# A change to a kernel

A Trainium2 kernel in raw Bass. Each change is traced through the code before it is run; then its result is given, and at the end why.

## The inputs

From the reference program:

~~~python
D_MODEL = 1024
BATCH = 1
SEQ = 512
DEPTH = 1
DEC_BATCH = 8
DEC_SEQ = 4
PAST_LEN = 1024
PAGE_SIZE = 128
GLA_HEADS = 4
GLA_DK = 64
GLA_DV = 128
GLA_GATE_RANK = 16
GLA_TAU = 16.0
GLA_CHUNK = 16
GLA_WIDTH = GLA_HEADS * GLA_DV
NSA_HEADS = 8
NSA_KV_GROUPS = 2
NSA_REP = NSA_HEADS // NSA_KV_GROUPS
NSA_DH = 64
NSA_WIDTH = NSA_HEADS * NSA_DH
KV_WIDTH = NSA_KV_GROUPS * NSA_DH
CMP_STRIDE = 16
CMP_LEN = 2 * CMP_STRIDE
SEL_BLOCK = 64
SEL_PER = SEL_BLOCK // CMP_STRIDE
SEL_TOP_N = 16
WINDOW = 512
Q_BLOCK = 64
D_FF = 2816
CONV_W = 3
RMS_EPS = 1e-6
BIG = 1e30
IN_SIZES = (GLA_HEADS * GLA_DK, GLA_HEADS * GLA_DK, GLA_WIDTH, GLA_GATE_RANK, GLA_WIDTH,
            NSA_WIDTH, KV_WIDTH, KV_WIDTH, KV_WIDTH, KV_WIDTH, KV_WIDTH, KV_WIDTH, 3 * NSA_HEADS)
D_IN = sum(IN_SIZES)
kernel_name = "hymba_gla_nsa_convffn_step"
~~~

The reference program's inputs, by name, type and shape:

~~~text
x_prompt: float32 [1, 512, 1024]
x_sample: float32 [8, 4, 1024]
cache_kv: float32 [1, 80, 128, 4, 2, 64]
cache_win: float32 [1, 8, 512, 2, 2, 64]
state_gla: float32 [1, 8, 4, 64, 128]
state_conv: float32 [1, 8, 2, 2816]
page_table: int32 [8, 8]
c_prompt: float32 [1, 1024]
c_sample: float32 [8, 1024]
norm1: float32 [1, 1024]
norm2: float32 [1, 1024]
w_ada: float32 [1, 1024, 6144]
b_ada: float32 [1, 6144]
w_in: float32 [1, 1024, 2856]
w_gla_a: float32 [1, 16, 256]
b_gla_a: float32 [1, 256]
gla_norm: float32 [1, 512]
q_norm: float32 [1, 64]
kc_norm: float32 [1, 64]
ks_norm: float32 [1, 64]
kw_norm: float32 [1, 64]
w_ck: float32 [1, 32, 64, 64]
w_cv: float32 [1, 32, 64, 64]
nsa_norm: float32 [1, 512]
w_out: float32 [1, 1024, 1024]
w_up: float32 [1, 1024, 2816]
w_gate: float32 [1, 1024, 2816]
conv_w: float32 [1, 3, 2816]
conv_b: float32 [1, 2816]
w_down: float32 [1, 2816, 1024]
~~~

## The kernel

This version passes the check below. Parts that the changes do not touch are left out, as marked.

~~~python
import math
from contextlib import ExitStack
import numpy as np
import concourse.bass as bass
from concourse import mybir
F32 = mybir.dt.float32
I32 = mybir.dt.int32
F32R = mybir.dt.float32r
ALU = mybir.AluOpType
ACT = mybir.ActivationFunctionType
AX = mybir.AxisListType
P = 128
D = 1024
KD = D // P
SEQ = 512
NB = 8
TS = 4
# ... lines 18 to 21 left out
TOK = SEQ + NS
# ... lines 23 to 25 left out
ROWS = [P] * QT + [NS]
# ... lines 27 to 33 left out
G = 2
R = 4
# ... lines 36 to 46 left out
SEQS = 1 + NB
# ... lines 48 to 50 left out
C_GQ, C_GV, C_GA, C_GR, C_NQ, C_KC, C_END = 0, 512, 1024, 1040, 1552, 2064, 2856
Z_GV, Z_Q, Z_KC, Z_VC, Z_KS, Z_VS, Z_KW, Z_VW, Z_NG = 0, 512, 1024, 1152, 1280, 1408, 1536, 1664, 1792
ZW = Z_NG + 3 * G * R
PTW = 1664
STREAM = ([("a", n) for n in range(4)]
          + [("w", C_GA, 528), ("w", 0, 512), ("w", C_GV, 512),
# ... lines 57 to 62 stand in the diff
    for n, item in enumerate(STREAM):
        if item[0] == "a":
            continue
        c0, width = item[1], item[2]
        if c0 == 0:
            units += [("f", n, ("gqk", j), P * j, P) for j in range(4)]
        elif c0 == C_GA:
            units += [("f", n, ("gr", j), 16 + P * j, P) for j in range(4)] + [("g", n, ("ga", 0), 0, 16)]
        else:
            z = 0 if c0 == C_GV else Z_Q + c0 - C_NQ
            units += [("t", n, (z, t), 0, width) for t in range(TILES)]
    return units
LATE = 176
UNITS = projection_units()
EARLY = 14
def constant_columns():
    at, cols = 0, {}
    for name, width in (("ident", P), ("eps", 1), ("fold", BAND), ("tri", P), ("tri16", P), ("stri", NS), ("stri16", NS),
# ... lines 81 to 83 left out
        cols[name] = (at, at + width)
        at += width
    return cols, at
# ... lines 87 to 129 left out
class Steps:
    def __init__(self, eng, sem):
        self.eng, self.sem, self.base, self.n, self.i, self.per = eng, sem, 0, 0, None, 0
    def mark(self, ins):
        ins.then_inc(self.sem, 1)
        self.n += 1
    def settle(self):
        at = self.base + self.n
        self.eng.wait_ge(self.sem, at if self.i is None else self.i * self.per + at)
    def link(self, ins):
        self.mark(ins)
        self.settle()
# ... lines 142 to 146 left out
def hybrid_layer(nc, A, out, cst):
    scr_gate = nc.dram_tensor("scr_gate", (SPT, G * R, TS, 3, TURNS), F32, kind="Internal").ap()
    with ExitStack() as ctx:
        def sb(name, shape, dt=F32):
            return ctx.enter_context(nc.sbuf_tensor(name, shape, dt))
        def sem(name):
            return ctx.enter_context(nc.semaphore(name))
        ctx.enter_context(nc.allow_non_contiguous_dma(reason="small gathers of gates and scalars"))
        twin = [ctx.enter_context(nc.psum_tensor(f"bank{n}", [P, 2, 512], F32)) for n in ("01", "23", "47", "56")]
        bank = [twin[n][:, h, :] for n, h in ((0, 0), (0, 1), (1, 0), (1, 1), (2, 0), (3, 0), (3, 1), (2, 1))]
# ... lines 157 to 167 left out
        with ExitStack() as scope:
            feat, ring, z, gr, qk, room, cs = [scope.enter_context(nc.sbuf_tensor(n, sh, F32)) for n, sh in shapes.items()]
# ... lines 170 to 175 left out
        mod = sb("mod", [P, 6 * KD, SEQS])
        gain = sb("gain", [P, KD, SEQS])
        cols = sb("cols", [P, 74])
# ... lines 179 to 199 left out
        def spread(ap, n):
            return ap.unsqueeze(len(ap.shape)).to_broadcast(list(ap.shape) + [n])
# ... lines 202 to 209 left out
        cond, cexp = at(0, P, rows=SEQS * KD), at(1024, P, rows=SEQS * KD)
# ... lines 211 to 290 left out
        feat_f, qk_f = feat[:, :, :].rearrange("p a b -> p (a b)"), qk[:, :, :].rearrange("p a b -> p (a b)")
# ... lines 292 to 297 left out
                return u_low[0][c], u_high[0][c]
            return u_low[1][0][:, 0:b - a], u_high[1][0][:, 0:b - a]
        def down_tile(s, k):
            c = k // KD
            low, high = down_part(s, c)
            w = slice((k - PARTS[c][0]) * P, (k - PARTS[c][0] + 1) * P)
            return low[:, w], high[:, w]
        ld_cond, ld_rows, ld_const, ld_consts, ld_x, ld_frows, ld_small = map(
            sem, ("ld_cond", "ld_rows", "ld_const", "ld_consts", "ld_x", "ld_frows", "ld_small"))
        ld_place = [sem(f"ld_place{n}") for n in range(4)]
        cols_t, cols_ok, cexp_ok, csil_ok, cT_t, cT_ok, conv_t, conv_ok = map(
            sem, ("cols_t", "cols_ok", "cexp_ok", "csil_ok", "cT_t", "cT_ok", "conv_t", "conv_ok"))
        ada_out, ada_row, ada_t, mod_ok = map(sem, ("ada_out", "ada_row", "ada_t", "mod_ok"))
        rstd_ok, xn_ok, xn_t, feat_ok, fe_ok, ld_x0 = map(sem, ("rstd_ok", "xn_ok", "xn_t", "feat_ok", "fe_ok", "ld_x0"))
        unit_out, unit_act, unit_dve, samp_out, samp_ok, sr_out, sr_ok = map(
            sem, ("unit_out", "unit_act", "unit_dve", "samp_out", "samp_ok", "sr_out", "sr_ok"))
        qsq_ok, qss_ok, qrs_ok, qn_ok, q_t, qT_ok, k_t, kT_ok, kv_ok = map(
            sem, ("qsq_ok", "qss_ok", "qrs_ok", "qn_ok", "q_t", "qT_ok", "k_t", "kT_ok", "kv_ok"))
        gexp_ok, gate_ok = map(sem, ("gexp_ok", "gate_ok"))
        la_out, la_ok, lal_ok, lag_ok, b_out, dl_ok, ex_ok, glaq_ok = map(
            sem, ("la_out", "la_ok", "lal_ok", "lag_ok", "b_out", "dl_ok", "ex_ok", "glaq_ok"))
        dec_ok, keyc_ok, att_out, att_ok, o_out, o_ok = map(
            sem, ("dec_ok", "keyc_ok", "att_out", "att_ok", "o_out", "o_ok"))
        ld_s0, vm_ok, sg_out, sg_ok = map(sem, ("ld_s0", "vm_ok", "sg_out", "sg_ok"))
        gla_over, ld_wk, ld_wv = map(sem, ("gla_over", "ld_wk", "ld_wv"))
        st, st_y = sem("st"), sem("st_y")
        st_gla, st_gate = sem("st_gla"), sem("st_gate")
        cmp_pe, cmp_dve, cmp_act = map(sem, ("cmp_pe", "cmp_dve", "cmp_act"))
        cs_out, cs_ok, ce_ok, cp_ok, cpt_out, cpt_ok = map(
            sem, ("cs_out", "cs_ok", "ce_ok", "cp_ok", "cpt_out", "cpt_ok"))
        hb_free, hb_ok, s_out, s_ok, e_ok, f_ok, t_out, ta_ok, td_ok = map(
            sem, ("hb_free", "hb_ok", "s_out", "s_ok", "e_ok", "f_ok", "t_out", "ta_ok", "td_ok"))
        pv_out, op_out, osq_ok, ov_ok, ss_out, orr_ok, mg_t = map(
            sem, ("pv_out", "op_out", "osq_ok", "ov_ok", "ss_out", "orr_ok", "mg_t"))
        ld_k = [[sem(f"ld_k{n}{h}") for h in range(2)] for n in range(2)]
        ld_v, v_free, dt_out, dt_act, dt_dve, dq_ok = map(sem, ("ld_v", "v_free", "dt_out", "dt_act", "dt_dve", "dq_ok"))
        da_pe, da_dve, da_act = map(sem, ("da_pe", "da_dve", "da_act"))
        ld_g, mx_act, mx_t, mx_ok = map(sem, ("ld_g", "mx_act", "mx_t", "mx_ok"))
        mgs_ok, mxq_ok = map(sem, ("mgs_ok", "mxq_ok"))
        gs_ok, init_ok = sem("gs_ok"), sem("init_ok")
        ld_w = [sem(f"ld_w{k}") for k in range(2)]
        ld_u = [[sem(f"ld_u{k}{j}") for j in range(2)] for k in range(2)]
        ld_d = [[sem(f"ld_d{k}{c}") for c in range(3)] for k in range(2)]
        w_high_ok, w_split, u_high_ok, u_split, d_high_ok, d_split = map(
            sem, ("w_high_ok", "w_split", "u_high_ok", "u_split", "d_high_ok", "d_split"))
        fh_ok, fl_ok, ah_ok, al_ok = map(sem, ("fh_ok", "fl_ok", "ah_ok", "al_ok"))
        y_ok, res_ok, a_ok = [[sem(f"{n}_ok{k}") for k in range(2)] for n in ("y", "res", "a")]
        y_out, yt_out = map(sem, ("y_out", "yt_out"))
        u_out, cv_ok, cvd_ok, gel_ok = map(sem, ("u_out", "cv_ok", "cvd_ok", "gel_ok"))
        ut_t, ut_ok = sem("ut_t"), sem("ut_ok")
        dve_steps, act_steps = sem("dve_steps"), sem("act_steps")
        ATT = [(r, br, t, g) for r in range(R) for br in range(2) for t in range(QT) for g in range(G)]
# ... lines 350 to 359 left out
        for n, item in enumerate(STREAM):
            mine = [u for u in UNITS if u[1] == n]
            done_a, done_u = done_a + (item[0] == "a"), done_u + len(mine)
            DONE.append((ada_out, done_a) if not mine else (sr_out, 4) if item[1] == 0 else (sr_out, 2) if item[1] == C_GA
                        else (unit_out, done_u - (mine[0][0] == "t")))
        ROWED = [STREAM.index(w) for w in (("w", 0, 512), ("w", C_GA, 528), ("w", C_GV, 512), ("w", C_NQ, 512), ("w", C_KC, 512),
# ... lines 366 to 373 left out
        def w_in_high(n, k):
# ... lines 375 to 377 left out
                return z[:, k, 1024:1536] if k < 5 else cs[:, EC + 2048 + (k - 5) * 512:EC + 2048 + (k - 4) * 512]
            if n == SPLIT[2]:
                return ring[:, 0, k * 512:(k + 1) * 512]
            return at(14000, KD, STREAM[n][2])[:, k, :]
        def w_in_raw(n, k):
# ... lines 383 to 389 stand in the diff
            return bank[(4 if m < 4 else 2 if m < 10 else 5) + m % 2]
        def ada_rows(m):
            if m >= 10:
                return zf[:, 6400 + (m - 10) * 512:6400 + (m - 9) * 512]
            return arow[(0 if m < 4 else 2 if m < 8 else 4) + m % 2]
        def stream_slot(n):
            p = PLACE[n]
            if p == 4:
                return at(14000, KD * 512)
            if p == 5:
                return at(6144, KD * 512)
            if p == 6:
                return zf[:, 2304:2304 + KD * 512]
            return ring[:, p, :] if p < 2 else zf[:, (p - 2) * SLOT:(p - 1) * SLOT]
# ... lines 404 to 410 stand in the diff
        def unit_home(unit):
            kind, _, (name, j), _, width = unit
            if kind == "t":
                return z[0:ROWS[j], j, name:name + width]
            return {"gqk": gqk[:, j, 0:SEQ], "ga": gaT[:, 0:SEQ], "gr": gr[:, j, 0:SEQ]}[name]
        PIECES = 7 * SPT
        def piece_home(p):
# ... lines 418 to 420 left out
            half = slice(w // 3 * 512, (w // 3 + 1) * 512)
            blocks = slice(w // 3 * 32, (w // 3 + 1) * 32)
            return dTs[:, s, half] if w % 3 == 2 else dTc[w % 3][:, :, s, blocks]
# ... lines 424 to 435 left out
            return bank[X_BANK[k]][:, 0:SEQ] if k < KD else bank[X_BANK[k]][:, P:P + KD * NS]
        def behind(eng, s, n):
            if n > 0:
                eng.wait_ge(s, n)
        block = ctx.enter_context(nc.Block())
        @block.sync
        def _(sp):
            sp.dma_start(cond[0:KD, :], A["c_prompt"].rearrange("s (k p) -> (s k) p", p=P)).then_inc(ld_cond, 16)
            sp.dma_start(cond[KD:SEQS * KD, :], A["c_sample"].rearrange("s (k p) -> (s k) p", p=P)).then_inc(ld_cond, 16)
            sp.dma_start(cs[:, 0:FIRST], cst[:, 0:FIRST]).then_inc(ld_const, 16)
            for name, first, n in (("norm1", 0, 8), ("norm2", 8, 8), ("b_ada", 16, 48), ("gla_norm", 66, 4)):
                sp.dma_start(rows[first:first + n, :],
                             A[name].rearrange("l (k p) -> (l k) p", p=P)).then_inc(ld_rows, 16)
            for name, row in (("kc_norm", 64), ("q_norm", 65)):
                for g in range(G):
                    sp.dma_start(rows[row:row + 1, g * DH:(g + 1) * DH], A[name]).then_inc(ld_rows, 16)
            nsa_rows = A["nsa_norm"].rearrange("l (g r d) -> (l r) g d", g=G, r=R)
            for g in range(G):
                sp.dma_start(rows[70:74, g * DH:(g + 1) * DH], nsa_rows[:, g, :]).then_inc(ld_rows, 16)
            w_ada = A["w_ada"].rearrange("l (k p) n -> (l p) k n", p=P)
            w_in = A["w_in"].rearrange("l (k p) n -> (l p) k n", p=P)
            def load_block_weights():
                for kv, name, ld in ((1, "w_cv", ld_wv), (0, "w_ck", ld_wk)):
                    halves = A[name][0].rearrange("(h j) d e -> h d j e", h=2)
# ... lines 460 to 462 left out
            for n, item in enumerate(STREAM):
                former = [m for m in range(n) if PLACE[m] == PLACE[n]]
                if former and PLACE[n] < 5:
                    sp.wait_ge(*DONE[former[-1]])
                if PLACE[n] == 4:
                    sp.wait_ge(xn_ok, TILES)
                if item == ("a", 7):
                    sp.wait_ge(unit_out, 23)
                if item == ("a", 9):
                    sp.wait_ge(*KC2_DONE)
                    load_block_weights()
                if item == ("a", 10):
# ... lines 475 to 483 stand in the diff
                    sp.dma_start(frows[0:16, :],
                                 A["state_conv"].rearrange("l b k f -> (l b k) f")).then_inc(ld_frows, 16)
                    sp.dma_start(frows[16:19, :], A["conv_w"][0]).then_inc(ld_frows, 16)
                    sp.dma_start(frows[19:20, :], A["conv_b"]).then_inc(ld_frows, 16)
                    sp.dma_start(wga[:, :], A["w_gla_a"][0]).then_inc(ld_small, 16)
                    sp.dma_start(bga[:, :], A["b_gla_a"]).then_inc(ld_small, 16)
                    for j, name in enumerate(("ks_norm", "kw_norm")):
                        sp.dma_start(kgain[:, j, :], A[name][0].partition_broadcast(P)).then_inc(ld_small, 16)
                    sp.dma_start(table[:, :],
                                 A["page_table"].rearrange("b n -> (b n)").unsqueeze(0)).then_inc(ld_small, 16)
                    sp.dma_start(cs[:, FIRST:EC], cst[:, FIRST:EC]).then_inc(ld_consts, 16)
            sp.wait_ge(ld_small, 80)
            cache = A["cache_kv"].rearrange("l n p a g d -> (l n) p (a g d)")
            window = A["cache_win"].rearrange("l b (t p) a g d -> (l b) p t (a g d)", p=P)
            def page_numbers(b):
                return [sp.value_load(table[0:1, b * PAGES + n:b * PAGES + n + 1],
                                      min_val=0, max_val=A["cache_kv"].shape[1] - 1) for n in range(PAGES)]
# ... lines 501 to 522 left out
            sp.dma_start(xt, A["x_prompt"].rearrange("b (t p) d -> (b p) t d", p=P)).then_inc(ld_x, 16)
            sp.dma_start(xst, A["x_sample"].rearrange("b t d -> (b t) d")).then_inc(ld_x, 16)
            sp.wait_ge(da_pe, 10 * (TURNS - 1) + 2)
            for n in range(KD):
                s = n % 2
                if n == 4:
                    sp.wait_ge(y_out, 1)
                    for m in (10, 11):
                        at_ = STREAM.index(("a", m))
                        sp.dma_start(stream_slot(at_).rearrange("p (k n) -> p k n", k=KD),
                                     w_ada[:, :, m * 512:(m + 1) * 512]).then_inc(ld_frows, 16)
# ... lines 534 to 549 left out
            w_down = A["w_down"][0].rearrange("(k p) n -> p k n", p=P)
            y_p, y_s = out[0].rearrange("b (t p) d -> (b p) t d", p=P), out[1].rearrange("b t d -> (b t) d")
            def load_down(n):
                for c, (k0, k1) in enumerate(PARTS):
# ... lines 554 to 559 left out
                    sp.dma_start(down_part(n % 2, c)[0].rearrange("p (k n) -> p k n", n=P),
                                 w_down[:, k0:k1, n * P:(n + 1) * P]).then_inc(ld_d[n % 2][c], 16)
            def store_result(n):
                sp.wait_ge(res_ok[n % 2], 2 * (n // 2) + 2)
                col = slice(n * P, (n + 1) * P)
# ... lines 565 to 572 left out
                if n + 2 < KD:
                    load_down(n + 2)
                store_result(n)
            sp.wait_ge(st, 16 * 12)
            sp.wait_ge(st_y, 16 * (2 + 2 * KD))
            sp.wait_ge(st_gla, 32)
            sp.wait_ge(st_gate, 16 * NB)
            sp.wait_ge(ld_g, 16)
            for s in (ld_cond, ld_const):
                sp.wait_ge(s, 16)
            sp.wait_ge(ld_consts, 32)
        @block.gpsimd
        def _(pool):
            kv_p, kv_s, win_p, win_s = out[2], out[3], out[4], out[5]
            pool.dma_start(x[:, 0:QT, :], A["x_prompt"].rearrange("b (t p) d -> (b p) t d", p=P)).then_inc(ld_x0, 16)
            pool.dma_start(x[0:NS, QT, :], A["x_sample"].rearrange("b t d -> (b t) d")).then_inc(ld_x0, 16)
            pool.wait_ge(feat_ok, 6)
            pool.dma_start(win_s[0, :, 0:WIN - TS].rearrange("b k a g d -> b (k a g d)"),
                           A["cache_win"][0, :, TS:WIN].rearrange("b k a g d -> b (k a g d)")).then_inc(st, 16)
# ... lines 592 to 598 left out
            pool.wait_ge(ld_consts, 16)
# ... lines 600 to 615 left out
            pool.wait_ge(ld_consts, 32)
# ... lines 617 to 621 left out
            for b in range(NB):
                pool.dma_start(scr_gate[b % SPT, :, :, :, b // SPT].rearrange("h t j -> t j h"),
                               gates[b * TS:(b + 1) * TS, QT, :].rearrange("t (j h) -> t j h", j=3)).then_inc(st_gate, 16)
# ... lines 625 to 630 left out
            for b in range(NB):
                pool.dma_start(win_s[0, b, WIN - TS:WIN].rearrange("t a g d -> t (a g d)"),
                               z[b * TS:(b + 1) * TS, QT, Z_KW:Z_NG]).then_inc(st, 16)
# ... lines 634 to 660 left out
            def square_sum(n):
                pool.wait_ge(mx_act, TILES + 4 + n)
                pool.tensor_tensor(hacc, hsq[0] if n == 1 else hacc, hsq[n % 2], ALU.add).then_inc(vm_ok, 1)
# ... lines 664 to 680 left out
            src, dst = per_seq(hT[:, :, SEQ:TOK]), per_seq(feat[:, :, SEQ:TOK])
            pool.tensor_tensor(dst, src, spread(gain[:, :, 1:SEQS], TS), ALU.mult).then_inc(vm_ok, 1)
            pool.wait_ge(mx_act, TILES + 4 + KD)
            pool.wait_ge(vm_ok, NB + KD - 1)
            pool.tensor_tensor(feat[:, :, SEQ:TOK], feat[:, :, SEQ:TOK], among(hrs[:, SEQ:TOK], KD), ALU.mult).then_inc(vm_ok, 1)
            pool.wait_ge(vm_ok, NB + KD)
            pool.tensor_tensor(dst, dst, spread(mod[:, 3 * KD:4 * KD, 1:SEQS], TS), ALU.add).then_inc(vm_ok, 1)
# ... lines 688 to 695 left out
        def _(pe):
            def flip(dst, src, n=P):
                return pe.transpose(dst, src, ident[0:n, 0:n])
            pe.wait_ge(ld_const, 16)
            pe.wait_ge(ld_rows, 16 * 10)
            flip(bank[0][:, 0:74], rows, 74).then_inc(cols_t, 1)
            pe.wait_ge(csil_ok, 1)
# ... lines 703 to 712 stand in the diff
            def norm_transposes(turn):
                pe.wait_ge(xn_ok, TILES * (turn + 1))
                norm_columns(turn, 0, 5)
                for k in range(KD):
                    last = flip(bank[6][:, k * NS:(k + 1) * NS], xn[0:NS, QT, k * P:(k + 1) * P], NS)
                last.then_inc(xn_t, 1)
            def ada_group(m):
                n = STREAM.index(("a", m))
                pe.wait_ge(*loaded(n))
                w = stream_slot(n)[:, 0:KD * 512].rearrange("p (k n) -> p k n", k=KD)
                if m == 4:
                    pe.wait_ge(unit_act, EARLY // 2)
                    pe.wait_ge(unit_dve, EARLY // 2)
                if m >= 2:
                    pe.wait_ge(mod_ok, m - 1)
                for k in range(KD):
                    band = slice((k % 4) * BAND, (k % 4 + 1) * BAND)
                    last = pe.matmul(ada_bank(m)[band, :], cT[:, k, :], w[:, k, :],
                                     start=(k < 4), stop=(k >= 4), skip_group_check=True)
                last.then_inc(ada_out, 1)
            def ada_flip(m):
                pe.wait_ge(ada_row, m + 1)
                for e in range(4):
                    last = pe.matmul(ada_bank(m)[:, e * SEQS:(e + 1) * SEQS], ada_rows(m)[:, e * P:(e + 1) * P],
                                     const("fold")[:, 0:SEQS], start=True, stop=True)
                last.then_inc(ada_t, 1)
            def unit_product(u):
                kind, n, dst, c0, width = UNITS[u]
                pe.wait_ge(*loaded(n))
                item = STREAM[n]
                w = stream_slot(n)[:, 0:KD * item[2]].rearrange("p (k n) -> p k n", k=KD)
                if u >= 4:
                    pe.wait_ge(unit_act if u % 2 == 0 else unit_dve, (u - 4) // 2 + 1 if u < EARLY else u // 2)
                b = unit_bank(u)
                if kind == "t" and dst[1] == QT:
                    r = ROWED.index(n)
                    pe.wait_ge(sr_ok, ROW_NTH[r])
                    last = pe.matmul(b[0:NS, 0:width], const("fold"), row_home(r)[:, 0:width], start=True, stop=True)
                elif kind == "g":
                    pe.wait_ge(sr_ok, BAND_NTH)
                    last = pe.matmul(b[0:width, :], const("fold")[:, 0:width], garow, start=True, stop=True)
                elif kind == "t":
                    i, rows_ = SPLIT.index(n), slice(dst[1] * P, (dst[1] + 1) * P)
                    out_ = b[:, 0:width]
                    def low_weights(stop):
                        pe.wait_ge(u_split, i + 1)
                        for k in range(KD):
                            ins = pe.matmul(out_, rounded(qk[:, k, rows_]), rounded(w_in_raw(n, k)),
                                            start=False, stop=(stop and k == KD - 1))
                        return ins
                    def low_features(stop):
                        for k in range(KD):
                            pe.wait_ge(fl_ok, k + 1)
                            ins = pe.matmul(out_, rounded(feat[:, k, rows_]), rounded(w_in_high(n, k)),
                                            start=False, stop=(stop and k == KD - 1))
                        return ins
                    for k in range(KD):
                        pe.wait_ge(fh_ok, k + 1)
                        pe.wait_ge(u_high_ok, KD // 2 * i + k // 2 + 1)
                        pe.matmul(out_, rounded(qk[:, k, rows_]), rounded(w_in_high(n, k)), start=(k == 0), stop=False)
                    if i == 0:
                        low_weights(False)
                        last = low_features(True)
                    else:
                        low_features(False)
                        last = low_weights(True)
                else:
                    for k in range(KD):
# ... lines 781 to 786 stand in the diff
                pe.wait_ge(*loaded(n))
                w = stream_slot(n)[:, 0:KD * item[2]].rearrange("p (k n) -> p k n", k=KD)
                c0 = 16 if item[1] == C_GA else 0
                if c0:
                    for k in range(KD):
                        pe.matmul(bank[6][0:16, 0:NS], w[:, k, 0:16], feat[:, k, SEQ:TOK], start=(k == 0), stop=(k == KD - 1))
                for k in range(KD):
                    band = slice((k % 4) * BAND, (k % 4 + 1) * BAND)
                    last = pe.matmul(bank[ROW_BANK[r]][band, 0:item[2] - c0], feat[:, k, SEQ:TOK], w[:, k, c0:item[2]],
                                     start=(k < 4), stop=(k >= 4), skip_group_check=True)
                last.then_inc(sr_out, 1)
            def gate_rows():
                n = ROWED[1]
                w = stream_slot(n)[:, 0:KD * 528].rearrange("p (k n) -> p k n", k=KD)
                for k in range(KD):
                    band = slice((k % 4) * BAND, (k % 4 + 1) * BAND)
                    last = pe.matmul(bank[4][band, :], w[:, k, 0:BAND], feat[:, k, 0:SEQ],
                                     start=(k < 4), stop=(k >= 4), skip_group_check=True)
                last.then_inc(sr_out, 1)
            def sample_columns(r):
                pe.wait_ge(sr_ok, ROW_NTH[r])
                for j in range(4):
                    dst = bank[7][:, j * NS:(j + 1) * NS] if r == 0 else bank[6][:, (j + 1) * NS:(j + 2) * NS]
                    last = pe.matmul(dst, row_home(r)[:, j * P:(j + 1) * P], const("fold"), start=True, stop=True)
                last.then_inc(samp_out, 1)
            pe.wait_ge(cT_ok, 1)
            ada_group(0)
# ... lines 814 to 828 stand in the diff
                        last = flip(bank[7][:, f * 20:(f + 1) * 20], frows[:, f * P:(f + 1) * P], 20)
                    last.then_inc(conv_t, 1)
                if u == 1:
                    gate_rows()
                if u == 3:
                    pe.wait_ge(feat_ok, 6)
                    pe.wait_ge(mod_ok, 4)
# ... lines 836 to 850 left out
            pe.wait_ge(mod_ok, 4)
            pe.wait_ge(ld_small, 80)
            pe.wait_ge(samp_ok, 2)
            pe.wait_ge(ld_consts, 16)
            pe.wait_ge(sr_ok, 5)
            for t in range(TILES):
                dst = bank[4 + t // 2][0:ROWS[t], (t % 2) * 256:(t % 2 + 1) * 256]
# ... lines 858 to 878 left out
            for step in range(2 * QT):
# ... lines 880 to 895 left out
                if step == 4:
                    pe.wait_ge(mod_ok, 6)
# ... lines 898 to 901 left out
                for hh in range(2):
                    part, head = slice(hh * DK, (hh + 1) * DK), 2 * p + hh
                    v = z[:, t, head * DV:(head + 1) * DV]
                    dst = bank[6 + hh][:, 0:P]
# ... lines 906 to 944 left out
            for half in range(2):
                pe.wait_ge(vm_ok, NB // 2 * (half + 1))
# ... lines 947 to 955 left out
            pe.wait_ge(mod_ok, 8)
# ... lines 957 to 990 left out
            pe.wait_ge(mod_ok, 9)
# ... lines 992 to 1000 left out
            pe.wait_ge(ld_consts, 32)
# ... lines 1002 to 1059 left out
            pe.wait_ge(mod_ok, 10)
# ... lines 1061 to 1116 left out
            def sample_turn(u, following):
# ... lines 1118 to 1165 left out
                if not following:
                    pe.wait_ge(ld_x, 32)
# ... lines 1168 to 1302 left out
            pe.wait_ge(mod_ok, 12)
            for n in range(1, FT):
                s = n % 2
                behind(pe, a_ok[s], n // 2)
                for j in range(2):
                    pe.wait_ge(u_split, US + 2 * n + j + 1)
                    for half in halves:
                        for k in range(KD):
                            w = slice(k * P, (k + 1) * P)
                            last = split_product(span[2 * s + j][:, half], u_high[s][j][:, w], u_low[s][j][:, w],
                                                 qk[:, k, half], feat[:, k, half], k == 0, k == KD - 1)
# ... lines 1314 to 1324 left out
            result_flips(KD - 1)
        @block.scalar
        def _(act_eng):
            a = act_eng
            steps = Steps(a, act_steps)
            def root(dst, src, scale):
                steps.link(a.activation(dst, src, ACT.Ln, bias=eps[0:src.shape[0]], scale=scale))
                return a.activation(dst, dst, ACT.Exp, scale=-0.5)
            a.wait_ge(ld_cond, 32)
            a.activation(cexp, cond, ACT.Exp, scale=-1.0).then_inc(cexp_ok, 1)
            a.wait_ge(ld_const, 16)
            def norm_roots(turn):
                for t in range(TILES):
                    m = ROWS[t]
                    steps.link(a.activation(junk[0:m], x[0:m, t, :], ACT.Square, accum_out=nss[0:m, t:t + 1]))
# ... lines 1340 to 1347 stand in the diff
            a.wait_ge(ld_x0, 32)
            a.wait_ge(init_ok, 1)
            norm_roots(0)
            norm(0)
            def unit_out_of_bank(n):
                home = unit_home(UNITS[n])
                a.wait_ge(unit_out, n + 1)
                a.activation(home, unit_bank(n)[0:home.shape[0], 0:home.shape[-1]], ACT.Copy).then_inc(unit_act, 1)
            def sample_rows_out(r):
                n = STREAM[ROWED[r]][2] - (16 if r == 1 else 0)
                a.wait_ge(sr_out, ROW_NTH[r])
                a.activation(row_home(r)[:, 0:n], bank[ROW_BANK[r]][:, 0:n], ACT.Copy).then_inc(sr_ok, 1)
            def weights_high(i):
                n = SPLIT[i]
                a.wait_ge(*loaded(n))
# ... lines 1363 to 1366 left out
            for n in range(0, EARLY, 2):
                unit_out_of_bank(n)
                if n == 2:
# ... lines 1370 to 1372 left out
                    for k in range(KD):
                        a.wait_ge(*normed(0, k))
                        a.activation(rounded(qk[:, k, 0:SEQ]), feat[:, k, 0:SEQ], ACT.Copy).then_inc(fh_ok, 1)
# ... lines 1376 to 1418 left out
            for step in range(2 * QT):
# ... lines 1420 to 1426 left out
                if step == 4:
                    sample_rows_out(5)
                    a.wait_ge(unit_out, 23)
# ... lines 1430 to 1474 left out
            def ada_row_out(m):
                a.wait_ge(ada_out, m + 1)
                a.activation(ada_rows(m), ada_bank(m)[:, :], ACT.Copy).then_inc(ada_row, 1)
# ... lines 1478 to 1515 left out
            def rounded_features(first, last):
                for k in range(first, min(last, KD)):
                    a.wait_ge(mx_ok, k + 1)
                    a.activation(rounded(qk[:, k, 0:SEQ]), feat[:, k, 0:SEQ], ACT.Copy).then_inc(fh_ok, 1)
                if last > KD:
                    a.wait_ge(mx_ok, KD + 2)
                    a.activation(rounded(qk[:, :, SEQ:TOK]), feat[:, :, SEQ:TOK], ACT.Copy).then_inc(fh_ok, 1)
# ... lines 1523 to 1591 left out
            for k in range(KD):
                if k == 2:
                    a.wait_ge(vm_ok, NB + KD + 1)
                    a.activation(rounded(qk[:, :, SEQ:TOK]), feat[:, :, SEQ:TOK], ACT.Copy).then_inc(fh_ok, 1)
                a.wait_ge(feat_ok, 6 + k + 1)
                a.activation(rounded(qk[:, k, 0:SEQ]), feat[:, k, 0:SEQ], ACT.Identity, bias=mod[:, 3 * KD + k, 0:1]).then_inc(fh_ok, 1)
# ... lines 1598 to 1636 left out
        @block.vector
        def _(v):
            steps = Steps(v, dve_steps)
            link = steps.link
            v.memset(nss[:, :], 1.0)
            steps.mark(v.memset(cT[:, :, :], 0.0))
            v.memset(gss[:, :, :], 1.0)
            v.memset(sq[:, :, :], 1.0).then_inc(init_ok, 1)
            v.wait_ge(ld_cond, 32)
            v.wait_ge(cexp_ok, 1)
            link(v.tensor_scalar(cexp, cexp, 1.0, None, ALU.add))
            link(v.reciprocal(cexp, cexp))
            v.tensor_tensor(cexp, cexp, cond, ALU.mult).then_inc(csil_ok, 1)
            v.wait_ge(cols_t, 1)
            link(v.tensor_copy(cols[:, :], bank[0][:, 0:74]))
            v.tensor_scalar(qgain[:, 0:1], cols[:, 65:66], -DH ** -0.5, None, ALU.mult).then_inc(cols_ok, 1)
            v.wait_ge(cT_t, 1)
            v.tensor_copy(cT[:, :, 0:SEQS],
                          bank[1][:, 0:KD * SEQS].rearrange("p (s k) -> p k s", k=KD)).then_inc(cT_ok, 1)
            def norm_rows(turn):
                v.wait_ge(rstd_ok, turn + 1)
# ... lines 1658 to 1698 stand in the diff
                    v.wait_ge(conv_t, 1)
                    v.tensor_copy(conv[:, :, :], bank[7][:, 0:FT * 20].rearrange("p (f c) -> p f c", c=20)).then_inc(conv_ok, 1)
                if n == 3:
                    v.wait_ge(samp_out, 1)
                    v.tensor_copy(gaT[:, SEQ:TOK], bank[6][0:16, 0:NS])
# ... lines 1704 to 1706 left out
                    for p in range(2):
                        steps.mark(v.tensor_scalar(silu[p], silu[p], 1.0, None, ALU.add))
# ... lines 1709 to 1712 left out
                    for h in range(H):
                        v.scalar_tensor_tensor(out=gr[:, h, :], in0=gr[:, h, :], scalar=cols[:, 66 + h:67 + h],
                                               in1=silu[h // 2][:, h % 2, :], op0=ALU.mult, op1=ALU.mult)
                if n == 7:
                    v.wait_ge(unit_out, 9)
                    v.wait_ge(sr_out, BAND_NTH)
                    for k in range(KD):
                        v.wait_ge(fh_ok, k + 1)
                        v.tensor_tensor(rounded(feat[:, k, 0:SEQ]), feat[:, k, 0:SEQ], high_part(qk[:, k, 0:SEQ]),
# ... lines 1722 to 1769 left out
            v.wait_ge(ld_consts, 16)
# ... lines 1771 to 1773 left out
            for step in range(2 * QT):
# ... lines 1775 to 1788 left out
                else:
                    link(v.tensor_scalar(utmp, U, efac[:, p, t:t + 1], None, ALU.mult))
                    v.scalar_tensor_tensor(out=S[:, p, :], in0=S[:, p, :], scalar=ebl[:, p, t:t + 1], in1=utmp,
                                           op0=ALU.mult, op1=ALU.add).then_inc(o_ok, 1)
# ... lines 1793 to 1803 left out
            def square_sums(job, out_, rows_, *shape):
# ... lines 1805 to 1809 left out
                v.tensor_reduce(out_, src, AX.X, ALU.add).then_inc(qss_ok, 1)
# ... lines 1811 to 1823 left out
            for t in range(TILES):
                m = ROWS[t]
                src = z[0:m, t, Z_Q:Z_KC].rearrange("p (g r d) -> p g r d", g=G, r=R)
                dst = qn[t][0:m].rearrange("p (r g d) -> p g r d", g=G, r=R)
                rs = sq[0:m, t, 0:8].rearrange("p (g r) -> p g r", g=G)
                v.tensor_tensor(dst, src, spread(rs, DH), ALU.mult).then_inc(qn_ok, 1)
# ... lines 1830 to 1835 left out
            for half in range(2):
                v.wait_ge(sg_out, 4 + half)
# ... lines 1838 to 1850 left out
            v.wait_ge(ld_small, 80)
# ... lines 1852 to 1896 left out
            v.wait_ge(ld_consts, 32)
# ... lines 1898 to 1904 left out
            v.tensor_tensor(every, spread(cmn, 32), every, ALU.subtract).then_inc(cs_ok, 1)
            def block_weights():
# ... lines 1907 to 1913 left out
                v.tensor_tensor(every, every, spread(crs, 32), ALU.mult).then_inc(cp_ok, 1)
            def biased(n):
                for u in (2 * n, 2 * n + 1):
# ... lines 1917 to 1922 left out
                    v.tensor_tensor_reduce(sc[u % 8][:, 0:w], bank[u % 4][:, 0:w], hb[:, 2 * r + g, SEQ - w:SEQ], 1.0, 3e38,
                                           ALU.add, ALU.min, smn[:, u % 8:u % 8 + 1]).then_inc(s_ok, 1)
            def gated(n):
                r, br, t, _ = ATT[2 * n]
# ... lines 1927 to 1959 left out
            for k, n in enumerate((2, 3, 5, 6)):
                v.wait_ge(mg_t, k + 1)
                v.tensor_tensor(feat[:, k, 0:SEQ], bank[n][:, :], gr[:, k, 0:SEQ], ALU.mult).then_inc(mx_ok, 1)
            v.wait_ge(orr_ok, 1)
            v.wait_ge(ov_ok, R)
            for r in range(R):
                v.tensor_tensor(feat[:, H + r, 0:SEQ], feat[:, H + r, 0:SEQ], orr, ALU.mult).then_inc(mx_ok, 1)
# ... lines 1967 to 1988 left out
            def sample_turn(u, following):
# ... lines 1990 to 1992 left out
                v.tensor_tensor(dwin[:, 0:WIN], bank[7][0:PR, :], const("wbias", PR), ALU.add).then_inc(da_dve, 1)
# ... lines 1994 to 2007 left out
                v.tensor_tensor_reduce(pc, bank[4][0:PR, 0:NCS], const("dcbias", PR)[:, 0:NCS], 1.0, 3e38,
                                       ALU.add, ALU.min, dsm[:, 0:1]).then_inc(da_dve, 1)
# ... lines 2010 to 2053 left out
                v.scalar_tensor_tensor(out=o, in0=bank[7][0:PR, 2 * P:3 * P],
                                       scalar=mine[:, 0:1].rearrange("p a b -> p (a b)"), in1=o,
                                       op0=ALU.mult, op1=ALU.add).then_inc(da_dve, 1)
# ... lines 2057 to 2061 left out
            def sample_rest(turn):
                v.wait_ge(fh_ok, FH + (9 if turn == 0 else 9 + 3))
# ... lines 2064 to 2072 left out
            v.tensor_tensor(sqs, feat[:, H:KD, SEQ:TOK], feat[:, H:KD, SEQ:TOK], ALU.mult).then_inc(mxq_ok, 1)
            link(v.tensor_tensor(feat[:, H:KD, SEQ:TOK], feat[:, H:KD, SEQ:TOK], spread(cols[:, 66 + H:66 + KD], NS), ALU.mult))
            v.wait_ge(mx_act, TILES + 3)
            v.tensor_tensor(feat[:, H:KD, SEQ:TOK], feat[:, H:KD, SEQ:TOK], among(ors, R), ALU.mult).then_inc(mx_ok, 2)
            def residual(first, n):
# ... lines 2078 to 2085 left out
                v.tensor_tensor(hT[:, n, SEQ:TOK], hT[:, n, SEQ:TOK], stmp[first], ALU.add).then_inc(y_ok[s], 1)
# ... lines 2087 to 2095 left out
            for k in range(KD):
                v.scalar_tensor_tensor(out=feat[:, k, 0:SEQ], in0=hT[:, k, 0:SEQ], scalar=gain[:, k, 0:1], in1=hrs[:, 0:SEQ],
                                       op0=ALU.mult, op1=ALU.mult).then_inc(feat_ok, 1)
            sample_rest(1)
            for k in range(KD):
                v.wait_ge(fh_ok, FH + 9 + k + 1 + (k > 1))
                v.scalar_tensor_tensor(out=rounded(feat[:, k, 0:SEQ]), in0=feat[:, k, 0:SEQ], scalar=mod[:, 3 * KD + k, 0:1],
                                       in1=high_part(qk[:, k, 0:SEQ]), op0=ALU.add, op1=ALU.subtract).then_inc(fl_ok, 1)
# ... lines 2104 to 2108 left out
            for n in range(FT):
# ... lines 2110 to 2122 left out
                v.scalar_tensor_tensor(out=cs_, in0=inp[:, :, 0:4], scalar=taps[:, 16:17], in1=cs_,
                                       op0=ALU.mult, op1=ALU.add).then_inc(cvd_ok, 1)
# ... lines 2125 to 2161 left out
~~~

## The check

Each version is built for the chip and then run in the instruction-level simulator with its race detector on. The run must end, and the outputs must be finite and agree with the reference within bounds. A version can fail by a data race, a semaphore race, a deadlock, NaN or inf, wrong values, a read of memory that it has not written, or a refusal by the build. The simulator fills memory that was never written with NaN and refuses most reads of bytes that still belong to an earlier tile.

## Change 1, to the kernel above

~~~diff
--- before.py
+++ after.py
@@ -57,6 +57,8 @@
              ("w", C_NQ, 512), ("w", C_KC, 512), ("a", 4), ("a", 5), ("a", 6),
              ("w", C_KC + 512, C_END - C_KC - 512), ("a", 7), ("a", 8), ("a", 9), ("a", 10), ("a", 11)])
 SLOT = KD * 528
+GROUP = [0, 2, 1, 3] + list(range(4, 12))
+HALVED = STREAM.index(("w", C_GA, 528))
 PLACE = [0, 1, 2, 3, 0, 1, 0, 1, 4, 0, 0, 1, 1, 0, 0, 0, 5, 6]
 def projection_units():
     units = []
@@ -383,7 +385,7 @@
             width = STREAM[n][2]
             return stream_slot(n)[:, k * width:(k + 1) * width]
         def norm_bank(k):
-            return bank[(0, 1, 2, 3, 7, 4, 5, 0)[k]]
+            return bank[(0, 1, 2, 3, 7, 4, 3, 2)[k]]
         def normed(turn, k):
             return (fe_ok, 4 * turn + k // 2 + 1) if k % 2 else (feat_ok, 6 * turn + k // 2 + 1)
         def ada_bank(m):
@@ -404,7 +406,8 @@
         def loaded(n):
             if PLACE[n] >= 4:
                 return ld_frows, 64 + 16 * (PLACE[n] - 4)
-            return ld_place[PLACE[n]], 16 * PLACE[:n + 1].count(PLACE[n])
+            return ld_place[PLACE[n]], 16 * (PLACE[:n + 1].count(PLACE[n])
+                                             + (PLACE[n] == PLACE[HALVED] and n >= HALVED))
         KC2_DONE = DONE[ROWED[5]]
         def unit_bank(n):
             return bank[n % 4] if n < EARLY else bank[n % 2]
@@ -475,9 +478,10 @@
                     sp.wait_ge(st_gla, 32)
                     sp.dma_start(cs[:, EC:CW], cst[:, EC:CW]).then_inc(ld_consts, 16)
                     break
-                c0, width = (item[1] * 512, 512) if item[0] == "a" else item[1:]
-                sp.dma_start(stream_slot(n)[:, 0:KD * width].rearrange("p (k n) -> p k n", k=KD),
-                             (w_ada if item[0] == "a" else w_in)[:, :, c0:c0 + width]).then_inc(loaded(n)[0], 16)
+                c0, width = (GROUP[item[1]] * 512, 512) if item[0] == "a" else item[1:]
+                for k in (slice(0, KD // 2), slice(KD // 2, KD)) if n == HALVED else (slice(0, KD),):
+                    sp.dma_start(stream_slot(n)[:, 0:KD * width].rearrange("p (k n) -> p k n", k=KD)[:, k, :],
+                                 (w_ada if item[0] == "a" else w_in)[:, k, c0:c0 + width]).then_inc(loaded(n)[0], 16)
                 if n == 8:
                     sp.dma_start(s0, A["state_gla"].rearrange("l b (p hh) d e -> (l hh d) b p e", p=2)).then_inc(ld_s0, 16)
                 if n == 5:
@@ -703,10 +707,10 @@
             flip(bank[1][:, 0:KD * SEQS], cexp, KD * SEQS).then_inc(cT_t, 1)
             def norm_columns(turn, first, last):
                 for k in range(first, last):
-                    if k == 5 or k == 6:
-                        pe.wait_ge(mod_ok, k - 2)
-                    if k == 7:
-                        pe.wait_ge(*normed(turn, 0))
+                    if k == 5:
+                        pe.wait_ge(mod_ok, 3)
+                    if k >= 6:
+                        pe.wait_ge(*normed(turn, 9 - k))
                     for t in range(QT):
                         ins = flip(norm_bank(k)[:, t * P:(t + 1) * P], xn[:, t, k * P:(k + 1) * P])
                     ins.then_inc(xn_t, 1)
@@ -781,6 +785,14 @@
                         last = pe.matmul(b[0:width, :], w[:, k, c0:c0 + width], feat[:, k, 0:SEQ],
                                          start=(k == 0), stop=(k == KD - 1))
                 last.then_inc(unit_out, 1)
+            def unit_part(u, k0, k1):
+                _, n, _, c0, width = UNITS[u]
+                w = stream_slot(n)[:, 0:KD * STREAM[n][2]].rearrange("p (k n) -> p k n", k=KD)
+                for k in range(k0, k1):
+                    pe.wait_ge(*normed(0, k))
+                    last = pe.matmul(unit_bank(u)[0:width, :], w[:, k, c0:c0 + width], feat[:, k, 0:SEQ],
+                                     start=(k == 0), stop=(k == KD - 1))
+                return last
             def sample_rows(r):
                 n = ROWED[r]
                 item = STREAM[n]
@@ -814,15 +826,21 @@
             ada_group(1)
             ada_flip(0)
             norm_transposes(0)
-            for m in (2, 3):
-                ada_group(m)
-                ada_flip(m - 1)
+            ada_flip(1)
+            ada_group(2)
+            ada_flip(2)
+            norm_columns(0, 5, KD)
+            ada_group(3)
             ada_flip(3)
-            norm_columns(0, 5, KD)
-            for k in range(KD):
-                pe.wait_ge(*normed(0, k))
+            pe.wait_ge(loaded(HALVED)[0], loaded(HALVED)[1] - 16)
+            unit_part(0, 0, KD // 2)
+            unit_part(1, 0, KD // 2)
+            pe.wait_ge(*loaded(HALVED))
             for u in range(EARLY):
-                unit_product(u)
+                if u < 2:
+                    unit_part(u, KD // 2, KD).then_inc(unit_out, 1)
+                else:
+                    unit_product(u)
                 if u == 2:
                     pe.wait_ge(ld_frows, 48)
                     for f in range(FT):
@@ -1340,8 +1358,8 @@
                 root(nss[:, :], nss[:, :], 1.0 / D).then_inc(rstd_ok, 1)
             def norm(turn):
                 first = 3 * KD * turn
-                a.wait_ge(feat_ok, 6 * turn + 1)
                 for k in range(1, KD, 2):
+                    a.wait_ge(cols_ok, 2 + k // 4)
                     a.wait_ge(xn_t, 9 * turn + k + 1 + (k > 4))
                     a.activation(feat[:, k, 0:SEQ], norm_bank(k)[:, :], ACT.Identity, bias=mod[:, first + k, 0:1],
                                  scale=gain[:, k, 0:1]).then_inc(fe_ok, 1)
@@ -1658,41 +1676,47 @@
                 for t in range(TILES):
                     m = ROWS[t]
                     v.tensor_scalar(xn[0:m, t, :], x[0:m, t, :], nss[0:m, t:t + 1], None, ALU.mult).then_inc(xn_ok, 1)
-            def norm(turn):
-                first = 3 * KD * turn
-                v.wait_ge(mod_ok, 4 if turn == 0 else 12)
-                link(v.scalar_tensor_tensor(out=gain[:, :, :], in0=mod[:, first + KD:first + 2 * KD, :], scalar=1.0,
-                                            in1=spread(cols[:, KD * turn:KD * (turn + 1)], SEQS),
-                                            op0=ALU.add, op1=ALU.mult))
-                for k in range(0, KD, 2):
-                    v.wait_ge(xn_t, 9 * turn + k + 1 + (k > 4))
-                    v.tensor_scalar(feat[:, k, 0:SEQ], norm_bank(k)[:, :], gain[:, k, 0:1], mod[:, first + k, 0:1],
+            def norm_half(first_k):
+                half = slice(first_k, first_k + KD // 2)
+                v.wait_ge(mod_ok, 2 + first_k // 2)
+                v.scalar_tensor_tensor(out=gain[:, half, :], in0=mod[:, KD + first_k:KD + first_k + KD // 2, :], scalar=1.0,
+                                       in1=spread(cols[:, half], SEQS), op0=ALU.add, op1=ALU.mult).then_inc(cols_ok, 1)
+                v.wait_ge(cols_ok, 2 + first_k // 4)
+                for k in range(first_k, first_k + KD // 2, 2):
+                    v.wait_ge(xn_t, k + 1 + (k > 4))
+                    v.tensor_scalar(feat[:, k, 0:SEQ], norm_bank(k)[:, :], gain[:, k, 0:1], mod[:, k, 0:1],
                                     ALU.mult, ALU.add).then_inc(feat_ok, 1)
-                v.wait_ge(xn_t, 9 * turn + 6)
+            def norm_samples():
+                v.wait_ge(xn_t, 6)
                 src = bank[6][:, 0:KD * NS].rearrange("p (k b t) -> p k b t", k=KD, t=TS)
                 dst = per_seq(feat[:, :, SEQ:TOK])
                 v.tensor_tensor(dst, src, spread(gain[:, :, 1:SEQS], TS), ALU.mult).then_inc(feat_ok, 1)
-                v.wait_ge(feat_ok, 6 * turn + 5)
-                v.tensor_tensor(dst, dst, spread(mod[:, first:first + KD, 1:SEQS], TS), ALU.add).then_inc(feat_ok, 1)
+                v.wait_ge(feat_ok, 5)
+                v.tensor_tensor(dst, dst, spread(mod[:, 0:KD, 1:SEQS], TS), ALU.add).then_inc(feat_ok, 1)
             def ada_row_out(m):
                 v.wait_ge(ada_out, m + 1)
                 v.tensor_copy(ada_rows(m), ada_bank(m)[:, :]).then_inc(ada_row, 1)
             def mod_group(m):
                 v.wait_ge(ada_t, m + 1)
-                v.tensor_tensor(mod[:, 4 * m:4 * m + 4, :],
+                n = GROUP[m]
+                v.tensor_tensor(mod[:, 4 * n:4 * n + 4, :],
                                 ada_bank(m)[:, 0:4 * SEQS].rearrange("p (e c) -> p e c", c=SEQS),
-                                spread(cols[:, 16 + 4 * m:20 + 4 * m], SEQS), ALU.add).then_inc(mod_ok, 1)
+                                spread(cols[:, 16 + 4 * n:20 + 4 * n], SEQS), ALU.add).then_inc(mod_ok, 1)
             def unit_out_of_bank(n):
                 home = unit_home(UNITS[n])
                 v.wait_ge(unit_out, n + 1)
                 v.tensor_copy(home, unit_bank(n)[0:home.shape[0], 0:home.shape[-1]]).then_inc(unit_dve, 1)
             ada_row_out(0)
             norm_rows(0)
-            for m in range(1, 4):
+            ada_row_out(1)
+            mod_group(0)
+            mod_group(1)
+            norm_half(0)
+            for m in (2, 3):
                 ada_row_out(m)
-                mod_group(m - 1)
-            mod_group(3)
-            norm(0)
+                mod_group(m)
+            norm_half(KD // 2)
+            norm_samples()
             for n in range(1, EARLY, 2):
                 unit_out_of_bank(n)
                 if n == 1:
~~~

### Trace

1. Hunks in order.
- H1: `GROUP = [0, 2, 1, 3, 4..11]`; `HALVED` is 4 (four "a" items precede `("w", C_GA, 528)`), and `PLACE[4] = 0`.
- H2: `norm_bank` for k=5,6,7 goes from banks 4,5,0 to 4,3,2.
- H3: `loaded(n)` adds 16 for place 0 and n ≥ 4.
- H4: ada loads take columns `GROUP[m]*512`; item 4 is loaded by two DMAs, both with `then_inc(loaded(n)[0], 16)` on `ld_place[0]`.
- H5: `norm_columns` waits: `mod_ok` 3 at k=5, `normed(turn, 9 - k)` at k=6,7.
- H6: new `unit_part`, with matmuls into `unit_bank(u)`.
- H7: the PE order is rearranged; new wait `loaded(HALVED)[1] - 16`.
- H8: the ACT `norm` waits on `cols_ok` instead of `feat_ok`.
- H9: the DVE `norm` is split into `norm_half` and `norm_samples`; `mod_group` writes `mod[:, 4n:4n+4]` with n = `GROUP[m]`; `cols_ok` gets two more increments.

2. Is the permutation consistent? Group m=1 loads columns 1024:1536 and writes `mod[:, 8:12]` with bias `cols[:, 24:28]`. Group m=2 loads 512:1024 and writes `mod[:, 4:8]` with `cols[:, 20:24]`.
- `norm_half(0)` reads `mod[:, 8:12]` (m=1) and `mod[:, 0:4]` (m=0) after `mod_ok >= 2`.
- `norm_half(4)` reads `mod[:, 12:16]` (m=3) and `mod[:, 4:8]` (m=2) after `mod_ok >= 4`.
- For m ≥ 4, `GROUP[m] = m`.
The weights, bias and destination agree, and the `mod_ok` waits also cover the same-engine reads.

3. `cols_ok` counts. The `qgain` write gives 1, `norm_half(0)` gives 2 and `norm_half(4)` gives 3, all on DVE.
- DVE waits 2 and 3 before reading `gain`.
- ACT waits `2 + k // 4`: 2 for k=1,3 and 3 for k=5,7. Each `gain` write was issued after its `mod_ok` wait, so ACT's `bias=mod[...]` is covered too.
- `cols` is written under `link(...)` earlier.
Other waiters on `cols_ok` may sit in lines left out.

4. `feat_ok` counts. k=0,2,4,6 give 1..4 and the two sample instructions give 5 and 6. `normed(0, k)` for even k is `k // 2 + 1`, which matches. `norm_samples` waits `feat_ok` 5 before its add, and reads `gain[:, :, 1:SEQS]` after the `cols_ok` 3 wait.

5. Banks. `ada_bank(m)` for m<4 is bank 4,5,4,5. Do the transposes collide with them or with the readers?
- `norm_transposes(0)` writes banks 0,1,2,3,7 and then 6, giving `xn_t` 1..6.
- `ada_group(2)` writes bank 4 after `mod_ok` 1. `ada_flip(2)` waits `ada_row` 3.
- k=5 writes bank 4 after `mod_ok` 3, the last read of group 2.
- k=6 writes bank 3 after `normed(0,3)` = `fe_ok` 2, ACT's read of bank 3.
- k=7 writes bank 2 after `normed(0,2)` = `feat_ok` 2.
- `ada_group(3)` writes bank 5 after `mod_ok` 2, and no transpose uses bank 5 now.
- Readers wait `xn_t` 7 (k=5), 8 (k=6), 9 (k=7), in line with the issue count.
Each bank reuse here has its wait.

6. Can PE and DVE block each other?
- DVE `mod_group(1)` needs `ada_t` 2. PE's `ada_flip(1)` needs `ada_row` 2, which DVE gives earlier, and `norm_transposes` needs `xn_ok` from `norm_rows(0)`, also earlier.
- `norm_half(0)` needs `xn_t` 1 and 3, issued before `ada_flip(1)`.
- PE's k=5 needs `mod_group(2)`, which needs `ada_flip(2)`, issued just before.
- PE's k=6 needs ACT's k=3, which needs only `cols_ok` 2 and `xn_t` 4.
- DVE `ada_row_out(3)` needs `ada_out` 4, reached after k=7.
- ACT's k=5 needs `cols_ok` 3, after `mod_group(3)` and `ada_flip(3)`.
No cycle forms in this stretch.

7. `unit_part` and the removed wait loop. `unit_part(0, 0, 4)` writes bank 0 after `normed(0,0)`, DVE's read of bank 0. `unit_part(1, 0, 4)` writes bank 1, and `normed(0,1)` was already passed in unit 0. The two groups are in different banks, so `start=(k == 0)` of one does not clear the other's bits. The second parts wait `normed(0, 4..7)`, so unit 2 (bank 2, reader k=7) and unit 3 (bank 3, reader k=6) come after those reads. `gate_rows` at u==1 writes bank 4 after `normed(0,5)`. All eight waits of the removed loop are therefore passed before any of these writes.

8. `ld_place[0]` totals. Place 0 serves n = 0, 4, 6, 9, 10, 13, 14, 15.
- n=0: one DMA, value 16, and `loaded(0)` = 16.
- n=4: two DMAs, value 48, and `loaded(4)` = 16·(2+1) = 48.
- n=6: `loaded(6)` = 16·(3+1) = 64, one more DMA.
- n=15: 16·(8+1) = 144, nine DMAs.
The full-count waits match the increments.

9. The partial wait. `pe.wait_ge(loaded(HALVED)[0], loaded(HALVED)[1] - 16)` waits for `ld_place[0] >= 32`. Does 32 mean that rows k=0..3 have landed?
- SP waits `DONE[0]` = (`ada_out`, 1). It then runs the inner loop `for k in (slice(0, KD // 2), slice(KD // 2, KD))` and issues both `dma_start`s back to back with no wait between them.
- Both add 16 to the same semaphore, starting from 16.
- The Trainium skill, "DMA: Bandwidth & Descriptors", states that completion is not FIFO per issuing engine. It also states that when two DMAs in flight share one semaphore, a wait for an intermediate multiple of 16 can pass on the later DMA's increments before the earlier one has landed.
- So 32 can be reached by the first half, by the second half, or by a mix such as 9 + 7.
- `unit_part(0, 0, 4)` then reads `w[:, 0:4, 16:144]` with nothing else ordering it after the first DMA. Its other waits, `normed(0, k)`, do not concern `w`.
The wait is ambiguous by construction. Both DMAs are issued once group 0 finishes, and no printed line makes the second wait for the first.

10. Remaining places. `pe.wait_ge(*loaded(HALVED))` at 48 covers both halves for the second parts, for `gate_rows` and for later units. `unit_out` still gets one increment per unit, so the `DONE` values hold. The new operands are legal: `gain[:, half, :]` and `mod` are SBUF, `tensor_scalar` has one PSUM input, and each matmul output is 128×512 fp32, one bank. The DMA slices have equal shapes, [128, 4, 528]. No allocation grows.

11. Weighing. Apart from other waiters on `cols_ok` in step 3, steps 2–8 and 10 close on printed lines. Step 9 does not: the wait for 32 on `ld_place[0]` can be met by different increments. It is present on every schedule, because the two DMAs are never ordered against each other. The unordered read of `w[:, 0:4, :]` follows from it and comes after the wait, so it ranks second; a report as a data race is possible. The forecast is a failure at that wait, as a semaphore race.

Verdict before the run: it fails with a semaphore race (chance of passing: 8 in 100).

### Result

The version failed with a semaphore race.

~~~text
SemaphoreRace: PE (I-2697) waits for semaphore $107 ld_place0 >= 32, which can be met by SP (I-70) (incremented it to 32) and also by SP (I-71) (incremented it to 48): on hardware the wait may pass after either.
~~~

## Trying a fix

Step 9 found this fault. I-70 and I-71 are SP's two half loads of item 4, both adding 16 to `ld_place0` from 16, and PE's wait I-2697 for 32 takes either. A repair must order the second increment after the first one, without needing another semaphore.

~~~diff
--- before.py
+++ after.py
@@ -481,4 +481,6 @@
                 c0, width = (GROUP[item[1]] * 512, 512) if item[0] == "a" else item[1:]
                 for k in (slice(0, KD // 2), slice(KD // 2, KD)) if n == HALVED else (slice(0, KD),):
+                    if k.start > 0:
+                        sp.wait_ge(loaded(n)[0], loaded(n)[1] - 16)
                     sp.dma_start(stream_slot(n)[:, 0:KD * width].rearrange("p (k n) -> p k n", k=KD)[:, k, :],
                                  (w_ada if item[0] == "a" else w_in)[:, k, c0:c0 + width]).then_inc(loaded(n)[0], 16)
~~~

SP now waits for 32 before it issues the second half, so 32 can only mean that item 0 and the first half have landed, and the step to 48 is ordered after the increments that PE's wait counts. No total changes, and the first half was issued without any new wait, so no deadlock follows. Later loads start later. What remains is a second fault that this message hid, perhaps an overlap in left-out lines. Chance of passing: 84 in 100.

The patched version passed the check.

The pass confirms that the message is gone and that the check finds no second fault behind it; the patched version was not run on a chip. The patch cures the fault with more order than needed: it gives up having both halves in flight, and holds SP's later loads too. Neither ordering the second increment after the first nor "without needing another semaphore" is a requirement: the second half could instead count on a semaphore of its own, with PE's full wait covering both.

## Why change 1 failed

The Trainium skill, "DMA: Bandwidth & Descriptors", gives the rule: completion is not FIFO per issuing engine, and two DMAs in flight on one semaphore can fill a partial count between them. A chip would be harmed: the matmuls could read weights not yet landed. In the original kernel one DMA per slot was in flight, held by `sp.wait_ge(*DONE[former[-1]])`.

The trace in hindsight. Step 9 decided it. Step 7's last sentence is too wide: `unit_part(0, 0, KD // 2)` writes bank 0, and `unit_part(1, 0, KD // 2)` bank 1, before PE waits for `normed(0, 4)` to `normed(0, 7)`; all eight waits are passed in unit 0's second part, before units 2 and 3 and `gate_rows`; no hazard follows, since each bank's own reader is waited for. The counts in step 8 recount as 16, 48, 64 and 144, and the patched version keeps them. The message settles step 11's doubt: the wait is reported, not the read of `w[:, 0:4, :]`. That read is a consequence, not a second fault; once SP's wait makes 32 mean the first half, PE's partial wait orders it. Step 3 left other `cols_ok` waiters to left-out lines. The patched version leaves the banks, `GROUP` and `cols_ok` lines as change 1 wrote them, so its pass supports the conclusions of steps 2 to 6 and the bank reuse in step 7.

To carry over. When one load is split into several DMAs so a consumer can start on the first part, check whether the parts share a semaphore: a wait below their full total does not say which part landed unless only one is in flight.
